# A change to a kernel

A Trainium2 kernel in raw Bass. Each change is traced through the code before it is run; then its result is given, and at the end why.

## The inputs

From the reference program:

~~~python
D_MODEL = 2048
BATCH = 1
SEQ = 256
DEPTH = 2
HEAD_DIM = 128
GRID_W = 64
BLOCK = 128
EPS = 1e-6
A_HEADS = 8
NA_ROWS = 8
NA_COLS = 16
B_Q_HEADS = 8
B_KV_HEADS = 2
AXIAL_THETA = 10000.0
C_Q_HEADS = 12
C_KV_HEADS = 4
C_WINDOW = 128
C_SIDE_BLOCKS = -(-C_WINDOW // BLOCK)
D_DILATIONS = ((128, 1), (512, 4), (2048, 16))
D_GROUPS = len(D_DILATIONS)
D_SLOTS = 4
D_Q_HEADS = D_GROUPS * D_SLOTS
ROPE_THETA = 500000.0
ROPE_DIMS = HEAD_DIM // 4
FFN_HIDDEN = ((-(-8 * D_MODEL // 3)) + 255) // 256 * 256
N_EVEN = (DEPTH + 1) // 2
N_ODD = DEPTH // 2
AB_IN = (3 * A_HEADS + B_Q_HEADS + 2 * B_KV_HEADS) * HEAD_DIM
AB_OUT = (A_HEADS + B_Q_HEADS) * HEAD_DIM
CD_IN = (C_Q_HEADS + 2 * C_KV_HEADS + D_Q_HEADS + 2 * D_SLOTS) * HEAD_DIM
CD_OUT = (C_Q_HEADS + D_SLOTS) * HEAD_DIM
kernel_name = "hybrid_natten_axial_window_dilated_encoder"
_drawn_inputs = setup_inputs
def setup_inputs(seed: int = 0) -> dict:
    key = jax.random.key(seed)
    ks = jax.random.split(key, 20)
    nrm = lambda k, shape, sc: jax.random.normal(k, shape, jnp.float32) * sc
    gain = lambda k, shape: 1.0 + 0.05 * jax.random.normal(k, shape, jnp.float32)
    return {
        "x": nrm(ks[0], (BATCH, SEQ, D_MODEL), 1.0),
        "attn_norm": gain(ks[1], (DEPTH, D_MODEL)),
        "ffn_norm": gain(ks[2], (DEPTH, D_MODEL)),
        "ab_w_in": nrm(ks[3], (N_EVEN, D_MODEL, AB_IN), D_MODEL ** -0.5),
        "ab_w_out": nrm(ks[4], (N_EVEN, AB_OUT, D_MODEL), AB_OUT ** -0.5),
        "a_q_norm": gain(ks[5], (N_EVEN, HEAD_DIM)),
        "a_k_norm": gain(ks[6], (N_EVEN, HEAD_DIM)),
        "a_rpb": nrm(ks[7], (N_EVEN, A_HEADS, 2 * NA_ROWS - 1, 2 * NA_COLS - 1), 0.5),
        "b_q_norm": gain(ks[8], (N_EVEN, HEAD_DIM)),
        "b_k_norm": gain(ks[9], (N_EVEN, HEAD_DIM)),
        "cd_w_in": nrm(ks[10], (N_ODD, D_MODEL, CD_IN), D_MODEL ** -0.5),
        "cd_w_out": nrm(ks[11], (N_ODD, CD_OUT, D_MODEL), CD_OUT ** -0.5),
        "c_q_norm": gain(ks[12], (N_ODD, HEAD_DIM)),
        "c_k_norm": gain(ks[13], (N_ODD, HEAD_DIM)),
        "c_sink": nrm(ks[14], (N_ODD, C_Q_HEADS), 0.5),
        "d_q_norm": gain(ks[15], (N_ODD, HEAD_DIM)),
        "d_k_norm": gain(ks[16], (N_ODD, HEAD_DIM)),
        "w_gate": nrm(ks[17], (DEPTH, D_MODEL, FFN_HIDDEN), D_MODEL ** -0.5),
        "w_up": nrm(ks[18], (DEPTH, D_MODEL, FFN_HIDDEN), D_MODEL ** -0.5),
        "w_down": nrm(ks[19], (DEPTH, FFN_HIDDEN, D_MODEL), FFN_HIDDEN ** -0.5),
    }
def setup_inputs(seed=0):
    import zlib
    import numpy as np
    out = dict(_drawn_inputs(seed))
    spreads = {}
    factors = {'attn_norm': 2.739,
     'a_q_norm': 5.45,
     'a_k_norm': 6.192,
     'b_q_norm': 8.0,
     'b_k_norm': 8.0,
     'c_q_norm': 8.0,
     'c_k_norm': 8.0,
     'c_sink': 8.0,
     'd_q_norm': 8.0,
     'd_k_norm': 8.0}
    for name, (base, spread) in spreads.items():
        noise = np.random.default_rng([zlib.crc32(name.encode()), seed]).standard_normal(out[name].shape)
        drawn = base * np.exp(spread * noise) if base else spread * noise
        out[name] = __import__('jax').numpy.asarray(drawn.astype(out[name].dtype))
    for name, factor in factors.items():
        out[name] = (out[name] * factor).astype(out[name].dtype)
    return out
~~~

## The kernel

This version passes the check below. Parts that the changes do not touch are left out, as marked.

~~~python
from contextlib import ExitStack
import concourse.bass as bass
from concourse import mybir
F32 = mybir.dt.float32
F32R = mybir.dt.float32r
BF16 = mybir.dt.bfloat16
ALU = mybir.AluOpType
ACT = mybir.ActivationFunctionType
AX = mybir.AxisListType
P = 128
SEQ = 256
TOK = SEQ // P
D_MODEL = 2048
FFN = 5632
DH = 128
N = 512
KC = D_MODEL // P
HC = FFN // P
XT = D_MODEL // N
HT = FFN // N
EPS = 1e-6
SCALE = DH ** -0.5
RING = 4
LEAD = RING - 1
UC = 2
KU = KC // UC
DOWN_UNITS = [(k, 2) for k in range(0, 20, 2)] + [(k, 1) for k in range(20, 24)] + [(k, 2) for k in range(24, HC, 2)]
DU = len(DOWN_UNITS)
assert DU % RING == 0 and KU % RING == 0 and sum(n for _, n in DOWN_UNITS) == HC
AB_TILES = [(8, "kv_b", 0), (6, "q_b", 0), (7, "q_b", 4), (0, "q_a", 0), (2, "k_a", 0), (4, "v_a", 0),
            (1, "q_a", 4), (3, "k_a", 4), (5, "v_a", 4)]
CD_TILES = [(8, "k_d", 0), (5, "q_d", 0), (6, "q_d", 4), (7, "q_d", 8), (3, "k_c", 0), (4, "v_c", 0),
            (0, "q_c", 0), (1, "q_c", 4), (2, "q_c", 8), (9, "v_d", 0)]
AB_ITEMS = ([("b", h, 25 + 3 * h, 30 + 3 * h, 32 + 3 * h) for h in range(8)]
            + [("a", h, t, t + 4, t + 6) for h, t in enumerate((50, 53, 56, 59, 72, 73, 74, 75))])
CD_ITEMS = ([("d", s, 43 + 4 * s, 48 + 4 * s, pv) for s, pv in enumerate((82, 83, 84, 87))]
# ... lines 37 to 39 left out
AB_CHUNKS = list(range(8, 16)) + list(range(8))
CD_CHUNKS = list(range(8)) + list(range(12, 16)) + list(range(8, 12))
CHUNK_OF = {"a": 0, "b": 8, "c": 0, "d": 12}
MASK_OF = {"c": 0, "d": 1}
OUT_UNITS = [(n, k) for half in range(2) for n in range(2) for k in range(4 * half, 4 * half + 4)]
OUT_UNITS += [(n, k) for n in range(2, XT) for k in range(KU)]
OUT_END = [max(i for i, (tile, _) in enumerate(OUT_UNITS) if tile == n) for n in range(XT)]
PAIR_UNITS = 2 * KU
# ... lines 48 to 85 left out
    def exp_tick(self, n):
        kind, _, at, *_ = self.items[n]
        return at + (3 if kind == "d" else 2)
    def qk_tick(self, p, after):
        return KU * (p + 1) + after
    def raw_stage(self, p):
        return 3 * (self.qk_rank[p] % 2)
    def block_tick(self, p):
        kind = self.tiles[p][1]
        return self.qk_tick(p, {"q_a": 1, "q_c": 1, "k_c": 3, "k_d": 3}.get(kind, 2))
    def tile_of(self, kind, head):
        for p, (_, k, h0) in enumerate(self.tiles):
            if k == kind and h0 <= head < h0 + 4:
                return p
        raise KeyError((kind, head))
# ... lines 101 to 105 left out
    for layer, (tiles, items, chunks) in enumerate(((AB_TILES, AB_ITEMS, AB_CHUNKS), (CD_TILES, CD_ITEMS, CD_CHUNKS))):
# ... lines 107 to 122 left out
    def __init__(self, eng, sem):
        self.eng, self.sem, self.n = eng, sem, 0
    def then(self, ins):
        self.n += 1
        ins.then_inc(self.sem, 1)
        self.eng.wait_ge(self.sem, self.n)
def encoder(nc, x, attn_gain, ffn_gain, ab_w_in, ab_w_out, a_gain, a_bias, b_gain, cd_w_in, cd_w_out,
            cd_gain, cd_gain_rot, sink, w_gate, w_up, w_down, ident, ident16, masks, axial, partial, out):
    ph, mixers, n_units = plan()
    with ExitStack() as ctx:
        def sb(name, shape, dt=F32, c=ctx):
            return c.enter_context(nc.sbuf_tensor(name, shape, dt))
        def sem(name):
            return ctx.enter_context(nc.semaphore(name))
        psum = ctx.enter_context(nc.psum_tensor("psum", [P, 8, N], F32))
        ACC = [psum[:, 0:2, :], psum[:, 2:4, :]]
        SCORES = 2
        TBANK = 5
        OBANK = 7
        ident_sb = sb("ident_sb", [P, P])
# ... lines 143 to 164 left out
        x_res = sb("x_res", [P, TOK, D_MODEL])
# ... lines 166 to 170 left out
        stage = [sb(f"stage{k}", [P, TOK, N]) for k in range(4)]
# ... lines 172 to 199 left out
            cd_pt = sb("cd_pt", [P, 2, TOK, SEQ], c=cd)
            partial_sb = sb("partial_sb", [P, 4, 2, TOK, 32], c=cd)
            cd_gain_sb = sb("cd_gain_sb", [P, 4, DH], c=cd)
        ht_hi = sb("ht_hi", [P, HC, SEQ], F32R)
        ht_lo = sb("ht_lo", [P, HC, SEQ], F32R)
        cd_rot_sb = sb("cd_rot_sb", [P, 4, 2, 32])
        x_loaded = [sem(f"x_loaded{j}") for j in range(XT)]
        ident_loaded = sem("ident_loaded")
        const_loaded = sem("const_loaded")
        const2_loaded = sem("const2_loaded")
        cd_const_loaded = sem("cd_const_loaded")
        bias_loaded = [sem(f"bias_loaded{k}") for k in range(2)]
        w_loaded = [sem(f"w_loaded{s}") for s in range(RING)]
        hi_ready = sem("hi_ready")
        lo_ready = sem("lo_ready")
# ... lines 215 to 246 left out
        def t_bank(f):
            return psum[:, TBANK + f % 2, :].rearrange("p (c t) -> p c t", c=2)
        def wait_read(eng, *fills):
            for f in fills:
                eng.wait_ge(t_read[f % 2], f // 2 + 1)
        def o_bank():
            return psum[:, OBANK, 0:SEQ]
        def heads_of(s, n):
            return s[:, :, 0:n * DH].rearrange("p t (h d) -> p t h d", d=DH)
        def keys_tensor(kind):
            return {"kv_b": kt_b, "k_a": kt_a, "k_c": kt_c, "k_d": kt_d}[kind]
        def query_tile(kind, h0):
            return {"q_b": qt_b, "q_a": qt_a, "q_c": qt_c, "q_d": qt_d}[kind][:, h0 // 4]
        def query(kind, h, tok):
            return {"a": qt_a, "b": qt_b, "c": qt_c, "d": qt_d}[kind][:, h // 4, tok, h % 4, :]
        def keys(kind, h):
            kt = {"a": kt_a, "b": kt_b, "c": kt_c, "d": kt_d}[kind]
            return kt[:, h // 4, :, :, h % 4, :].rearrange("p a t i -> p t a i")
        def query_scale(m, kind, h):
            return q_scale[:, m.scale_rank[m.tile_of("q_" + kind, h)], :, h % 4]
        def landed_chunk(c):
            return land_sb[:, :, :, c, :].rearrange("p a t i -> p t a i")
        def pt_of(layer, n):
            if layer == 0:
                return ab_pt[:, n % 2]
            return d_pt[:, n] if n < 4 else cd_pt[:, n % 2]
        def residual_use(layer, name, n):
            p = ph[name, layer]
            if name == "down":
                return 0, n + p["a"]
            return (1, p["b"]) if n == 1 else (0, p["a"] + max(n - 1, 0))
        def residual_units(layer, name, n):
            p = ph[name, layer]
            return p["u"] + (OUT_END[n] + 1 if name == "out" else (n + 1) * DU)
        def wait_residual(eng, layer, name, n):
            pair, use = residual_use(layer, name, n)
            eng.wait_ge(acc_free[pair], use * 2 + 2)
        def moved(name, n):
            return name == "out" and isinstance(n, int) and n < 2
        def turn_count(layer, name, n):
            return n + (ph[name, layer]["th"] - 2 * XT) // 2 + 1 - 2 * (layer + 1)
        def split_count(layer, name, half):
            return ph[name, layer]["th"] - 2 * XT + half + 1
        RES = {("out", 0): 0, ("down", 0): XT, ("out", 1): 2 * XT, ("down", 1): 3 * XT}
        LN_OF = {("out", 0): 1, ("down", 0): 2, ("out", 1): 3}
        GAIN_OF = [0, 2, 1, 3]
# ... lines 293 to 295 left out
        block_dram = nc.dram_tensor("block_dram", (P, 4, TOK * 4 * 32), F32, kind="Internal").ap()
        block = ctx.enter_context(nc.Block())
        @block.sync
        def _(sp):
            def load(u, slot, src, c0, n, cols, first=False):
                if not first:
                    sp.wait_ge(lo_ready, u - RING + 1)
                rows = src[c0 * P:(c0 + n) * P, cols].rearrange("(c p) n -> p c n", p=P)
                sp.dma_start(w_raw[:, slot, 0:n, :], rows).then_inc(w_loaded[slot], 16)
            def load_input(j):
                xv = x.rearrange("(t p) n -> p t n", p=P)
                sp.dma_start(x_res[:, :, j * N:(j + 1) * N], xv[:, :, j * N:(j + 1) * N]).then_inc(x_loaded[j], 16)
            def move_blocks(layer, v):
                m = mixers[layer]
                moves = [(m.block_tick(p) + RING + LEAD + 1, p) for p in m.qk_tiles]
                moves += [(KU * len(m.tiles) + OUT_END[n] + RING + LEAD + 1, None) for n in range(2)]
                for i, (at, p) in enumerate(moves):
                    move = m.move0 + i
                    kind = "residual" if p is None else m.tiles[p][1]
                    run = TOK * 32 * (2 if kind == "kv_b" else 4)
                    if v == at:
                        sp.wait_ge(blocks_ready, move + 1)
                        if move:
                            sp.wait_ge(landed, 64 * move)
                        sp.dma_start(block_dram[:, :, 0:run], turn_sb[:, :, 0:run]
                                     ).then_inc(blocks_out, 16)
                    if v == at + 1:
                        sp.wait_ge(blocks_out, 16 * (move + 1))
                        if kind[0] == "k":
                            dst = keys_tensor(kind)[:, m.tiles[p][2] // 4]
                        else:
                            dst = land_sb[:]
                            done = m.finish_rank[p] if p is not None else m.finished + len(m.finish_rank)
                            if done:
                                sp.wait_ge(qk_ready, done)
                            if i == len(moves) - 1:
                                sp.wait_ge(tile_split, split_count(layer, "out", 1))
                        dst = dst.rearrange("p a t c i -> p a (t c i)")
                        for b in range(4):
                            src = block_dram[:, b, 0:run].rearrange("(a j) x -> j a x", a=4)
                            sp.dma_start(dst[32 * b:32 * b + 32], src).then_inc(landed, 64 // 4)
            constants = [(axial_sb[:], axial, const2_loaded), (b_gain_sb[:], b_gain, const2_loaded),
                         (gain_a[:], a_gain, const2_loaded), (sink_sb[:], sink, const2_loaded),
                         (mask_sb[:], masks, const2_loaded), (ident16_sb[:], ident16, const2_loaded),
                         (gain_x[:, 2:4, :], ffn_gain, const2_loaded), (cd_rot_sb[:], cd_gain_rot, const2_loaded),
                         (bias_sb[:, 0], a_bias[0], bias_loaded[0]), (bias_sb[:, 1], a_bias[1], bias_loaded[1])]
            sp.dma_start(ident_sb[:], ident).then_inc(ident_loaded, 16)
            load_input(0)
            for layer in range(2):
                m = mixers[layer]
                for p, (col, _, _) in enumerate(m.tiles):
                    for k in range(KU):
                        u = ph["in", layer]["u"] + KU * p + k
                        if 1 <= u < XT:
                            load_input(u)
                        move_blocks(layer, KU * p + k)
                        load(u, k % RING, w_in[layer], UC * k, UC, slice(col * N, col * N + N), first=u < RING)
                        if RING <= u < RING + len(constants) // 2:
                            for dst, src, loaded in constants[2 * (u - RING):2 * (u - RING) + 2]:
                                sp.dma_start(dst, src).then_inc(loaded, 16)
                for i, (n, k) in enumerate(OUT_UNITS):
                    move_blocks(layer, KU * len(m.tiles) + i)
                    load(ph["out", layer]["u"] + i, i % RING, w_out[layer], m.chunks[UC * k], UC,
                         slice(n * N, n * N + N))
                with sp.Fori(0, HT) as i:
                    for half, w in enumerate((w_gate[layer], w_up[layer])):
                        for k in range(KU):
                            load(i * (2 * KU) + (ph["up", layer]["u"] + half * KU + k), k % RING, w, UC * k, UC,
                                 bass.ds(i * N, N))
                with sp.Fori(0, XT) as n:
                    for k, (c0, nc_) in enumerate(DOWN_UNITS):
                        load(n * DU + (ph["down", layer]["u"] + k), k % RING, w_down[layer], c0, nc_, bass.ds(n * N, N))
        @block.tensor
        def _(pe):
            def unit(u, slot, hi, lo, chunks, pair, use, first, last):
                pe.wait_ge(lo_ready, u + 1)
                for tok in range(TOK):
                    if first:
                        pe.wait_ge(acc_free[pair], use * TOK + (tok + 1 - TOK)) if use_positive(use, tok) else None
                    ts = slice(tok * P, tok * P + P)
                    for c, chunk in enumerate(chunks):
                        acc = ACC[pair][:, tok, :]
                        nc.tensor.matmul(acc, hi[:, chunk, ts], w_hi[:, slot, c, :], start=first and c == 0, stop=False)
                        nc.tensor.matmul(acc, hi[:, chunk, ts], w_lo[:, slot, c, :], start=False, stop=False)
                        end = last and c == len(chunks) - 1
                        mm = nc.tensor.matmul(acc, lo[:, chunk, ts], w_hi[:, slot, c, :], start=False, stop=end)
                    if last and tok == 0:
                        mm.then_inc(acc_done[pair], 1)
                mm.then_inc(unit_used, 1)
            def use_positive(use, tok):
                return not isinstance(use, int) or use > 0
            def wait_t_free(f):
                if f >= 2:
                    wait_read(pe, f - 2)
            def transposes(src, bank):
                for c in range(2):
                    for tok in range(TOK):
                        mm = nc.tensor.transpose(t_bank(bank)[:, c, tok * P:tok * P + P], src(c, tok), ident_sb[:])
                mm.then_inc(t_full, 1)
            def attention(layer, t):
                m = mixers[layer]
                for n, (kind, h, _, at, _) in enumerate(m.items):
                    if t == at:
                        f = m.fill["p", n]
                        pe.wait_ge(probs_ready, m.head0 + n + 1)
                        pe.wait_ge(t_read[0], XT + f)
                        slot = 0 if kind == "d" else n % 3
                        transposes(lambda kt, qt: probs[:, slot, qt, kt * P:kt * P + P], 0)
                for n in m.pv:
                    kind, h, _, _, at = m.items[n]
                    if t == at:
                        r = m.pv_rank[n]
                        pe.wait_ge(t_read[0], XT + m.fill["p", n] + 1)
                        vt = {"a": v_a, "b": v_b, "c": v_c, "d": v_d}[kind]
                        vh = {"a": h, "b": h // 4, "c": h // 3, "d": h}[kind]
                        vp = {"a": m.tile_of("v_a", h) if kind == "a" else 0, "b": 0,
                              "c": m.v_tiles[0], "d": m.v_tiles[-1]}[kind]
                        pe.wait_ge(acc_free[0], TOK * (ph["in", layer]["a"] + vp + 1))
                        if m.head0 + r:
                            pe.wait_ge(ot_ready, m.head0 + r)
                        for kt in range(TOK):
                            mm = nc.tensor.matmul(o_bank(), vt[:, kt, vh * DH:vh * DH + DH],
                                                  pt_of(layer, n)[:, kt, :], start=kt == 0, stop=kt == TOK - 1)
                        mm.then_inc(o_full, 1)
                for n, (kind, h, at, *_) in enumerate(m.items):
                    if t == at:
                        need = {"a": ("k_a", h), "b": ("q_b", h), "c": ("q_c", h), "d": ("q_d", 8 + h)}[kind]
                        p = m.tile_of(*need)
                        pe.wait_ge(qk_ready, m.finish_rank[p] + 1)
                        if kind in "cd" and n in (0, 4):
                            pe.wait_ge(const2_loaded, CONST2)
                        for what, count in m.bank_waits[n].items():
                            pe.wait_ge({"biased": biased, "exp_done": exp_done}[what], count)
                        for g, b in enumerate(m.banks[n]):
                            qh = 4 * g + h
                            kh = {"a": h, "b": h // 4, "c": h // 3, "d": h}[kind]
                            for tok in range(TOK):
                                dst = psum[:, SCORES + b, tok * SEQ:tok * SEQ + SEQ]
                                if kind in "cd":
                                    nc.tensor.matmul(dst, ident16_sb[:], mask_sb[:, MASK_OF[kind] + g, tok, :],
                                                     start=True, stop=False)
                                mm = nc.tensor.matmul(dst, query(kind, qh, tok), keys(kind, kh),
                                                      start=kind in "ab", stop=True)
                        mm.then_inc(l_full, 1)
            def input_transposes(j):
                pe.wait_ge(x_loaded[j], 16)
                for half in range(2):
                    wait_t_free(2 * j + half)
                    transposes(lambda c, tok: x_res[:, tok, (4 * j + 2 * half + c) * P:(4 * j + 2 * half + c + 1) * P],
                               half)
            pe.wait_ge(ident_loaded, 16)
            input_transposes(0)
            for layer in range(2):
                m, pi, po, pu, pd = mixers[layer], *(ph[s, layer] for s in ("in", "out", "up", "down"))
                for p in range(len(m.tiles)):
                    for k in range(KU):
                        t = KU * p + k
                        if layer == 0 and p == 0 and k % 2 == 0 and k // 2 + 1 < XT:
                            input_transposes(k // 2 + 1)
                        if p == 0:
                            if layer == 0:
                                wait_read(pe, k)
                            else:
                                pe.wait_ge(tile_split, split_count(0, "down", k))
                        unit(pi["u"] + t, k % RING, xt_hi, xt_lo, (2 * k, 2 * k + 1), 0, pi["a"] + p, k == 0, k == KU - 1)
                        attention(layer, t)
                for i, (n, k) in enumerate(OUT_UNITS):
                    chunks = m.chunks[2 * k:2 * k + 2]
                    if n == 0:
                        ready = max(m.pv_rank[j] for j, (kind, h, *_) in enumerate(m.items) if CHUNK_OF[kind] + h in chunks)
                        pe.wait_ge(ot_ready, m.head0 + ready + 1)
                    pair, use = residual_use(layer, "out", n)
                    unit(po["u"] + i, i % RING, ht_hi, ht_lo, chunks, pair, use, k == 0, k == KU - 1)
                    if i < PAIR_UNITS:
                        attention(layer, KU * len(m.tiles) + i)
                def up_tile(i, first):
                    for half in range(2):
                        for k in range(KU):
                            if first and half == 0:
                                pe.wait_ge(tile_split, split_count(layer, "out", k))
                            unit(i * (2 * KU) + (pu["u"] + half * KU + k), k % RING, xt_hi, xt_lo, (2 * k, 2 * k + 1),
                                 half, i + (pu["a"] if half == 0 else pu["b"]), k == 0, k == KU - 1)
                up_tile(0, True)
                with pe.Fori(0, HT - 1) as j:
                    up_tile(j + 1, False)
                def down_tile(n, first):
                    for k, (c0, nch) in enumerate(DOWN_UNITS):
                        if first:
                            pe.wait_ge(tile_split, split_count(layer, "up", (c0 + nch - 1) // 2))
                        unit(n * DU + (pd["u"] + k), k % RING, ht_hi, ht_lo, range(c0, c0 + nch), 0, n + pd["a"],
                             k == 0, k == DU - 1)
# ... lines 487 to 490 left out
        def _(act):
            def split(u, slot, n=UC, ring_full=True):
                act.wait_ge(w_loaded[slot], loads(u, slot))
                if ring_full:
                    act.wait_ge(unit_used, u - RING + 1)
                nc.scalar.activation(w_hi[:, slot, 0:n, :], w_raw[:, slot, 0:n, :], ACT.Copy).then_inc(hi_ready, 1)
            def loads(u, slot):
                if isinstance(u, int):
                    return 16 * (u // RING + 1)
                return u * (16 // RING) + 16 - (16 // RING) * slot
            def tok_done(pair, tok, uses, units):
                if tok == 0:
                    act.wait_ge(acc_done[pair], uses)
                else:
                    act.wait_ge(unit_used, units)
            def fill_to_xt(f_count, bank, chunk, gain, gain_col):
                act.wait_ge(t_full, f_count)
                for c in range(2):
                    ins = nc.scalar.activation(chunk_of(xt_hi, chunk, c), t_bank(bank)[:, c, :], ACT.Copy,
                                               scale=gain_of(gain, gain_col, c))
                ins.then_inc(t_hi, 1)
            def chunk_of(t, chunk, c):
                return t[:, bass.ds(chunk + c, 1), :].rearrange("p c t -> p (c t)")
            def gain_of(gain, col, c):
                return gain_x[:, gain, bass.ds(col + c, 1)]
            def residual_ssq(layer, name, n):
                wait_residual(act, layer, name, n)
                act.wait_ge(ssq_done, n + XT * LN_OF[name, layer])
                for tok in range(TOK):
                    ins = nc.scalar.activation(stage[2][:, tok, :], stage[0][:, tok, :], ACT.Square,
                                               accum_out=ssq[:, tok, bass.ds(n, 1)])
                ins.then_inc(ssq_done, 1)
            def residual_hi(layer, name, n):
                gain = GAIN_OF[LN_OF[name, layer]]
                if moved(name, n):
                    act.wait_ge(landed, 64 * (mixers[layer].move0 + len(mixers[layer].qk_tiles) + n + 1))
                else:
                    act.wait_ge(turned, turn_count(layer, name, n))
                for half in range(2):
                    for c in range(2 * half, 2 * half + 2):
                        if moved(name, n):
                            dst = xt_hi[:, n * 4 + c, :].rearrange("p (t a i) -> p t a i", t=TOK, a=4)
                            src = landed_chunk(c)
                        else:
                            dst, src = chunk_of(xt_hi, n * 4, c), turn_sb[:, c, :]
                        ins = nc.scalar.activation(dst, src, ACT.Copy, scale=gain_of(gain, n * 4, c))
                    ins.then_inc(t_hi, 1)
            def store(n):
                dst = out.rearrange("(t p) n -> p t n", p=P)
                for tok in range(TOK):
                    act.wait_ge(acc_free[0], n * 2 + (2 * ph["down", 1]["a"] + tok + 1))
                    act.dma_start(dst[:, tok, bass.ds(n * N, N)], stage[0][:, tok, :]).then_inc(stored, 16)
            def silu(layer, i):
                pu = ph["up", layer]
                for tok in range(TOK):
                    tok_done(0, tok, i + (pu["a"] + 1), i * (2 * KU) + (pu["u"] + KU))
                    ins = nc.scalar.activation(stage[0][:, tok, :], ACC[0][:, tok, :], ACT.Silu,
                                               scale=rstd[:, 2 * layer + 1, tok:tok + 1])
                    ins.then_inc(acc_free[0], 1)
            def hidden_hi(layer, i):
                act.wait_ge(turned, turn_count(layer, "up", i))
                for half in range(2):
                    nc.scalar.activation(ht_hi[:, bass.ds(i * 4 + 2 * half, 2), :], turn_sb[:, 2 * half:2 * half + 2, :],
                                         ACT.Copy).then_inc(t_hi, 1)
            def evacuate(layer, p):
                m, pi = mixers[layer], ph["in", layer]
                _, kind, h0 = m.tiles[p]
                if p == 0:
                    act.wait_ge(rstd_ready, 2 * layer + 1)
                    act.wait_ge(x_stored, RES["out", layer] + 1)
                raw = stage[m.raw_stage(p)] if kind[0] in "qk" else None
                if kind[0] in "qk" and m.qk_rank[p] > 1:
                    act.wait_ge(blocks_ready, m.move0 + m.qk_rank[p] - 1)
                for tok in range(TOK):
                    tok_done(0, tok, pi["a"] + p + 1, pi["u"] + KU * (p + 1))
                    scale = rstd[:, 2 * layer, tok:tok + 1]
                    acc = ACC[0][:, tok, :]
                    if kind == "kv_b":
                        nc.scalar.activation(v_b[:, tok, :], acc[:, 2 * DH:], ACT.Copy, scale=scale)
                        nc.scalar.activation(raw[:, tok, 0:2 * DH], acc[:, 0:2 * DH], ACT.Copy,
                                             scale=scale).then_inc(acc_free[0], 1)
                    elif kind[0] == "v":
                        dst = {"v_a": v_a, "v_c": v_c, "v_d": v_d}[kind][:, tok, h0 * DH:h0 * DH + N]
                        nc.scalar.activation(dst, acc, ACT.Copy, scale=scale).then_inc(acc_free[0], 1)
                    else:
                        nc.scalar.activation(raw[:, tok, :], acc, ACT.Copy, scale=scale).then_inc(acc_free[0], 1)
            def attention(layer, t):
# ... lines 578 to 616 left out
                for n, (kind, h, at, *_) in enumerate(m.items):
                    if t == m.exp_tick(n):
# ... lines 619 to 621 left out
                        for tok in range(TOK):
                            bias, den = negmax[:, s, tok:tok + 1], denom[:, s, tok:tok + 1]
                            if kind == "d":
                                src = psum[:, SCORES:SCORES + 3, tok * SEQ:tok * SEQ + SEQ]
                                ins = nc.scalar.activation(probs[:, :, tok, :], src, ACT.Exp, bias=bias, scale=SCALE,
                                                           accum_out=den)
# ... lines 628 to 630 left out
                            else:
                                src = psum[:, SCORES + banks[0], tok * SEQ:tok * SEQ + SEQ]
                                ins = nc.scalar.activation(probs[:, n % 3, tok, :], src, ACT.Exp, bias=bias,
                                                           scale=query_scale(m, kind, h)[:, tok:tok + 1], accum_out=den)
                        if kind == "c":
                            ins = nc.scalar.activation(sinkexp[:, s, :], negmax[:, s, :], ACT.Exp, bias=sink_sb[:, h:h + 1])
                        ins.then_inc(exp_done, 1)
                        if kind == "a" and h + 2 < 8:
                            act.dma_start(bias_sb[:, h % 2], a_bias[h + 2]).then_inc(bias_loaded[h % 2], 16)
            act.dma_start(gain_x[:, 0:2, :], attn_gain).then_inc(const_loaded, 16)
            act.wait_ge(const_loaded, CONST)
            nc.scalar.activation(table_warm[:], gain_x[:, 0, 0:1], ACT.Exp, scale=0.0)
            def input_hi(j):
                for half in range(2):
                    fill_to_xt(2 * j + half + 1, half, 4 * j + 2 * half, 0, 4 * j + 2 * half)
            def input_ssq(j):
                act.wait_ge(x_loaded[j], 16)
                if j:
                    act.wait_ge(ssq_done, j)
                for tok in range(TOK):
                    ins = nc.scalar.activation(stage[2][:, tok, :], x_res[:, tok, j * N:(j + 1) * N], ACT.Square,
                                               accum_out=ssq[:, tok, j:j + 1])
                ins.then_inc(ssq_done, 1)
            for layer in range(2):
                m, pi, po, pu, pd = mixers[layer], *(ph[s, layer] for s in ("in", "out", "up", "down"))
                for p in range(len(m.tiles)):
                    for k in range(KU):
                        u = pi["u"] + KU * p + k
                        if k == LEAD and p:
                            evacuate(layer, p - 1)
                        if layer == 0 and p == 0 and k % 2 == 0:
                            input_hi(k // 2)
                        split(u, k % RING, ring_full=u >= RING)
                        if layer == 0 and p == 0 and k % 2 == 1:
                            input_ssq(k // 2)
                        attention(layer, KU * p + k - LEAD)
                        if layer == 1 and p == 0 and k == LEAD + 3:
                            residual_hi(0, "down", XT - 1)
                        if layer == 1 and p == 0 and k == LEAD + 2:
                            residual_ssq(0, "down", XT - 1)
                            act.wait_ge(unit_used, pi["u"])
# ... lines 672 to 684 left out
                def up_tile(i, first):
                    for half in range(2):
                        for k in range(KU):
# ... lines 688 to 697 left out
                            if not first and half == 0 and k == LEAD + 3:
                                hidden_hi(layer, i - 1)
                up_tile(0, True)
                with act.Fori(0, HT - 1) as j:
                    up_tile(j + 1, False)
                def down_tile(n, first):
                    for k, (_, nch) in enumerate(DOWN_UNITS):
# ... lines 705 to 713 left out
                        elif k == LEAD + 1:
                            store(n - 1)
                down_tile(0, True)
                with act.Fori(0, XT - 1) as j:
                    down_tile(j + 1, False)
            store(XT - 1)
            act.wait_ge(stored, 16 * TOK * (XT + 1))
        @block.vector
        def _(dve):
            step = Steps(dve, dve_step)
            def split(u, slot, n=UC):
                dve.wait_ge(hi_ready, u + 1)
                nc.vector.tensor_tensor(w_lo[:, slot, 0:n, :], w_raw[:, slot, 0:n, :],
                                        w_hi[:, slot, 0:n, :].bitcast(F32), ALU.subtract).then_inc(lo_ready, 1)
            def tok_done(pair, tok, uses, units):
                if tok == 0:
                    dve.wait_ge(acc_done[pair], uses)
                else:
                    dve.wait_ge(unit_used, units)
            def fill_to_xt(hi_count, bank, chunk, gain, gain_col):
                dve.wait_ge(t_hi, hi_count)
                for c in range(2):
                    hi = xt_hi[:, bass.ds(chunk + c, 1), :].rearrange("p c t -> p (c t)")
                    lo = xt_lo[:, bass.ds(chunk + c, 1), :].rearrange("p c t -> p (c t)")
                    ins = nc.vector.scalar_tensor_tensor(out=lo, in0=t_bank(bank)[:, c, :],
                                                         scalar=gain_x[:, gain, bass.ds(gain_col + c, 1)],
                                                         in1=hi.bitcast(F32), op0=ALU.mult, op1=ALU.subtract)
                ins.then_inc(t_read[bank], 1)
            def residual_add(layer, name, n):
                if (name, layer) == ("down", 1):
                    dve.wait_ge(x_stored, RES[name, layer] + 1)
                    dve.wait_ge(stored, n * (16 * TOK) + 16 * TOK)
                else:
                    dve.wait_ge(x_stored, n + (RES[name, layer] + 1))
                    dve.wait_ge(ssq_done, n + XT * LN_OF[name, layer])
                if name == "out" and isinstance(n, int) and 1 <= n <= 2:
                    dve.wait_ge(blocks_ready, mixers[layer].move0 + len(mixers[layer].qk_tiles) + n)
                pair, use = residual_use(layer, name, n)
                for tok in range(TOK):
                    tok_done(pair, tok, use + 1, residual_units(layer, name, n))
                    ins = nc.vector.tensor_tensor(stage[0][:, tok, :], ACC[pair][:, tok, :],
                                                  x_res[:, tok, bass.ds(n * N, N)], ALU.add)
                    ins.then_inc(acc_free[pair], 1)
# ... lines 757 to 771 left out
            def residual_blocks(layer, n):
                m = mixers[layer]
                wait_residual(dve, layer, "out", n)
                blocks(m.move0 + len(m.qk_tiles) + n, stage[0], 4)
# ... lines 776 to 795 left out
            def mean_square(ln):
                dve.wait_ge(ssq_done, XT * (ln + 1))
                nc.vector.tensor_reduce(msq[:], ssq[:], AX.X, ALU.add).then_inc(msq_ready, 1)
            def hidden(layer, i):
                pu = ph["up", layer]
                dve.wait_ge(acc_free[0], i * 2 + (2 * pu["a"] + 2))
                for tok in range(TOK):
                    tok_done(1, tok, i + (pu["b"] + 1), (i + 1) * (2 * KU) + pu["u"])
                    ins = nc.vector.scalar_tensor_tensor(out=stage[1][:, tok, :], in0=ACC[1][:, tok, :],
                                                         scalar=rstd[:, 2 * layer + 1, tok:tok + 1],
                                                         in1=stage[0][:, tok, :], op0=ALU.mult, op1=ALU.mult)
                    ins.then_inc(acc_free[1], 1)
            def hidden_lo(layer, i):
                dve.wait_ge(turned, turn_count(layer, "up", i))
                for half in range(2):
                    dve.wait_ge(t_hi, i * 2 + (ph["up", layer]["th"] + half + 1))
                    cs = bass.ds(i * 4 + 2 * half, 2)
                    ins = nc.vector.tensor_tensor(ht_lo[:, cs, :], turn_sb[:, 2 * half:2 * half + 2, :],
                                                  ht_hi[:, cs, :].bitcast(F32), ALU.subtract)
                    ins.then_inc(tile_split, 1)
# ... lines 816 to 829 left out
            def rotate_partial(which, dst, n1, n0, n2):
                cos = partial_sb[:, which, 0].unsqueeze(2).broadcast_to([P, TOK, 4, 32])
                nc.vector.tensor_tensor(n1, n2, cos, ALU.mult)
                for s in range(2):
                    sin = partial_sb[:, which, 1, :, 16 * s:16 * s + 16].unsqueeze(2).broadcast_to([P, TOK, 4, 16])
                    ins = nc.vector.tensor_tensor(n0[:, :, :, 16 * s:16 * s + 16], n2[:, :, :, 16 - 16 * s:32 - 16 * s],
                                                  sin, ALU.mult)
                step.then(ins)
                step.then(nc.vector.tensor_tensor(dst, n0, n1, ALU.add))
# ... lines 839 to 849 left out
            def head_squares(layer, q, nh):
                dve.wait_ge(sq_ready, mixers[layer].qk0 + q + 1)
                if mixers[layer].qk0 + q:
                    dve.wait_ge(hrstd_ready, TOK * (mixers[layer].qk0 + q))
                for tok in range(TOK):
                    nc.vector.tensor_reduce(head_ssq[:, tok:tok + 1, 0:nh], heads_of(stage[1], nh)[:, tok:tok + 1], AX.X,
                                            ALU.add).then_inc(hssq_ready, 1)
            def scale_heads(layer, q, dst, src):
                nh = dst.shape[2]
                for tok in range(TOK):
                    dve.wait_ge(hrstd_ready, TOK * (mixers[layer].qk0 + q) + tok + 1)
                    r = head_rstd[:, tok, 0:nh].unsqueeze(2).broadcast_to([P, nh, DH])
                    ins = nc.vector.tensor_tensor(dst[:, tok], src[:, tok], r, ALU.mult)
                step.then(ins)
# ... lines 864 to 915 left out
            def attention(layer, t):
# ... lines 917 to 930 left out
                for n, (kind, h, at, *_) in enumerate(m.items):
                    s = n % 4
                    if t == at + 1:
# ... lines 934 to 957 left out
                        else:
                            b = m.banks[n][0]
                            src = psum[:, SCORES + b, :].rearrange("p (t k) -> p t k", t=TOK)
                            step.then(nc.vector.tensor_reduce(rowmax[:, s], src, AX.X, ALU.max))
                        if kind == "d":
# ... lines 963 to 977 left out
                        step.then(nc.vector.reciprocal(rdenom[:, s], denom[:, s]))
                        slot = 0 if kind == "d" else n % 3
                        for tok in range(TOK):
                            ins = nc.vector.tensor_scalar(probs[:, slot, tok, :], probs[:, slot, tok, :],
                                                          rdenom[:, s, tok:tok + 1], None, ALU.mult)
                        ins.then_inc(probs_ready, 1)
            def input_lo(j):
                for half in range(2):
                    fill_to_xt(2 * j + half + 1, half, 4 * j + 2 * half, 0, 4 * j + 2 * half)
            for layer in range(2):
                m, pi, po, pu, pd = mixers[layer], *(ph[s, layer] for s in ("in", "out", "up", "down"))
                for p in range(len(m.tiles)):
                    for k in range(KU):
                        if layer == 1 and p == 0 and k == LEAD - 1:
                            residual_add(0, "down", XT - 1)
                        if layer == 0 and p == 0 and k % 2 == 0:
                            input_lo(k // 2)
                        split(pi["u"] + KU * p + k, k % RING)
                        if layer == 0 and p == 0 and k == KU - 1:
                            mean_square(0)
                        attention(layer, KU * p + k - LEAD)
                        if layer == 1 and p == 0 and LEAD - 1 <= k < LEAD + 3:
                            turn(0, "down", XT - 1, k - LEAD + 1)
                        if layer == 0 and p == 1 and k == 0:
                            dve.wait_ge(const2_loaded, CONST2)
# ... lines 1003 to 1075 left out
        def _(pool):
            step = Steps(pool, pool_step)
            step.then(nc.gpsimd.memset(minus_half[:], -0.5))
            nc.gpsimd.sem_inc(x_stored, 1)
            nc.gpsimd.sem_inc(stored, 16 * TOK)
            def norm_rstd(ln):
                pool.wait_ge(msq_ready, ln + 1)
                step.then(nc.gpsimd.tensor_scalar(msq_eps[:], msq[:], 1.0 / D_MODEL, EPS, ALU.mult, ALU.add))
                nc.gpsimd.tensor_tensor(rstd[:, ln], msq_eps[:], minus_half[:, 0:TOK], ALU.pow).then_inc(rstd_ready, 1)
            def head_rstds(layer):
                m = mixers[layer]
                for q, p in enumerate(m.qk_tiles):
                    nh = 2 if m.tiles[p][1] == "kv_b" else 4
                    for tok in range(TOK):
                        pool.wait_ge(hssq_ready, TOK * (m.qk0 + q) + tok + 1)
                        mean, eps, dst = 1.0 / DH, EPS, head_rstd[:, tok, 0:nh]
                        if p in m.scale_rank:
                            mean, eps, dst = 1.0, DH * EPS, q_scale[:, m.scale_rank[p], tok]
                        step.then(nc.gpsimd.tensor_scalar(head_eps[:, tok, 0:nh], head_ssq[:, tok, 0:nh], mean, eps,
                                                          ALU.mult, ALU.add))
                        nc.gpsimd.tensor_tensor(dst, head_eps[:, tok, 0:nh], minus_half[:, 0:nh],
                                                ALU.pow).then_inc(hrstd_ready, 1)
            def keep_residual(layer, name):
                if name == "out":
                    for n in range(XT):
                        wait_residual(pool, layer, name, n)
                        nc.gpsimd.tensor_copy(x_res[:, :, n * N:n * N + N], stage[0][:]).then_inc(x_stored, 1)
                    return
                with pool.Fori(0, XT) as n:
                    wait_residual(pool, layer, name, n)
                    nc.gpsimd.tensor_copy(x_res[:, :, bass.ds(n * N, N)], stage[0][:]).then_inc(x_stored, 1)
            norm_rstd(0)
            head_rstds(0)
            keep_residual(0, "out")
            norm_rstd(1)
            keep_residual(0, "down")
            norm_rstd(2)
            head_rstds(1)
            keep_residual(1, "out")
            norm_rstd(3)
def rope_tables(pos, dims, theta):
    import numpy as np
    half = dims // 2
    inv = np.exp((-np.log(theta) * np.arange(half) * (2.0 / dims))).astype(np.float32)
    ang = (pos.astype(np.float32)[:, None] * inv[None, :]).astype(np.float32).astype(np.float64)
    cos, sin = np.cos(ang), np.sin(ang)
    return (np.concatenate([cos, cos], 1).astype(np.float32), np.concatenate([-sin, sin], 1).astype(np.float32))
def kernel(**inputs):
# ... lines 1124 to 1128 left out
    cols, rows_n, kr, win = 64, SEQ // 64, min(8, SEQ // 64), 16
    pos = np.arange(SEQ)
    def bcast(v):
        return np.ascontiguousarray(np.broadcast_to(v[None], (P,) + v.shape))
    def by_partition(t):
        return np.ascontiguousarray(np.moveaxis(t.reshape(TOK, P, *t.shape[1:]), 0, 1))
# ... lines 1135 to 1176 left out
    for name, v in arrays.items():
        feeds[f"in_{name}"] = np.ascontiguousarray(v)
        args.append(nc.dram_tensor(f"in_{name}", v.shape, mb.dt.from_np(v.dtype), kind="ExternalInput").ap())
    out = nc.dram_tensor("out", (SEQ, D_MODEL), mb.dt.float32, kind="ExternalOutput").ap()
# ... lines 1181 to 1184 left out
~~~

## The check

Each version is built for the chip and then run in the instruction-level simulator with its race detector on. The run must end, and the outputs must be finite and agree with the reference within bounds. A version can fail by a data race, a semaphore race, a deadlock, NaN or inf, wrong values, a read of memory that it has not written, or a refusal by the build. The simulator fills memory that was never written with NaN and refuses most reads of bytes that still belong to an earlier tile.

## Change 1, to the kernel above

~~~diff
--- before.py
+++ after.py
@@ -26,6 +26,7 @@
 KU = KC // UC
 DOWN_UNITS = [(k, 2) for k in range(0, 20, 2)] + [(k, 1) for k in range(20, 24)] + [(k, 2) for k in range(24, HC, 2)]
 DU = len(DOWN_UNITS)
+WARM = 10
 assert DU % RING == 0 and KU % RING == 0 and sum(n for _, n in DOWN_UNITS) == HC
 AB_TILES = [(8, "kv_b", 0), (6, "q_b", 0), (7, "q_b", 4), (0, "q_a", 0), (2, "k_a", 0), (4, "v_a", 0),
             (1, "q_a", 4), (3, "k_a", 4), (5, "v_a", 4)]
@@ -203,8 +204,9 @@
         ht_hi = sb("ht_hi", [P, HC, SEQ], F32R)
         ht_lo = sb("ht_lo", [P, HC, SEQ], F32R)
         cd_rot_sb = sb("cd_rot_sb", [P, 4, 2, 32])
-        x_loaded = [sem(f"x_loaded{j}") for j in range(XT)]
+        x_loaded = [sem(f"x_loaded{h}") for h in range(KU)]
         ident_loaded = sem("ident_loaded")
+        warm_ready = sem("warm_ready")
         const_loaded = sem("const_loaded")
         const2_loaded = sem("const2_loaded")
         cd_const_loaded = sem("cd_const_loaded")
@@ -302,9 +304,10 @@
                     sp.wait_ge(lo_ready, u - RING + 1)
                 rows = src[c0 * P:(c0 + n) * P, cols].rearrange("(c p) n -> p c n", p=P)
                 sp.dma_start(w_raw[:, slot, 0:n, :], rows).then_inc(w_loaded[slot], 16)
-            def load_input(j):
+            def load_input(h):
+                cols = slice(h * UC * P, (h + 1) * UC * P)
                 xv = x.rearrange("(t p) n -> p t n", p=P)
-                sp.dma_start(x_res[:, :, j * N:(j + 1) * N], xv[:, :, j * N:(j + 1) * N]).then_inc(x_loaded[j], 16)
+                sp.dma_start(x_res[:, :, cols], xv[:, :, cols]).then_inc(x_loaded[h], 16)
             def move_blocks(layer, v):
                 m = mixers[layer]
                 moves = [(m.block_tick(p) + RING + LEAD + 1, p) for p in m.qk_tiles]
@@ -339,14 +342,13 @@
                          (mask_sb[:], masks, const2_loaded), (ident16_sb[:], ident16, const2_loaded),
                          (gain_x[:, 2:4, :], ffn_gain, const2_loaded), (cd_rot_sb[:], cd_gain_rot, const2_loaded),
                          (bias_sb[:, 0], a_bias[0], bias_loaded[0]), (bias_sb[:, 1], a_bias[1], bias_loaded[1])]
-            sp.dma_start(ident_sb[:], ident).then_inc(ident_loaded, 16)
             load_input(0)
             for layer in range(2):
                 m = mixers[layer]
                 for p, (col, _, _) in enumerate(m.tiles):
                     for k in range(KU):
                         u = ph["in", layer]["u"] + KU * p + k
-                        if 1 <= u < XT:
+                        if 1 <= u < KU:
                             load_input(u)
                         move_blocks(layer, KU * p + k)
                         load(u, k % RING, w_in[layer], UC * k, UC, slice(col * N, col * N + N), first=u < RING)
@@ -437,27 +439,30 @@
                                 mm = nc.tensor.matmul(dst, query(kind, qh, tok), keys(kind, kh),
                                                       start=kind in "ab", stop=True)
                         mm.then_inc(l_full, 1)
-            def input_transposes(j):
-                pe.wait_ge(x_loaded[j], 16)
-                for half in range(2):
-                    wait_t_free(2 * j + half)
-                    transposes(lambda c, tok: x_res[:, tok, (4 * j + 2 * half + c) * P:(4 * j + 2 * half + c + 1) * P],
-                               half)
+            def input_transposes(h):
+                pe.wait_ge(x_loaded[h], 16)
+                wait_t_free(h)
+                transposes(lambda c, tok: x_res[:, tok, (2 * h + c) * P:(2 * h + c + 1) * P], h % 2)
+            pe.wait_ge(warm_ready, 1)
+            blank = stage[3][:, 0, :].bitcast(BF16)
+            for _ in range(WARM):
+                nc.tensor.matmul(psum[:, OBANK, :], blank[:, 0:P], blank[:, 0:N], start=True, stop=True)
             pe.wait_ge(ident_loaded, 16)
             input_transposes(0)
+            input_transposes(1)
             for layer in range(2):
                 m, pi, po, pu, pd = mixers[layer], *(ph[s, layer] for s in ("in", "out", "up", "down"))
                 for p in range(len(m.tiles)):
                     for k in range(KU):
                         t = KU * p + k
-                        if layer == 0 and p == 0 and k % 2 == 0 and k // 2 + 1 < XT:
-                            input_transposes(k // 2 + 1)
                         if p == 0:
                             if layer == 0:
                                 wait_read(pe, k)
                             else:
                                 pe.wait_ge(tile_split, split_count(0, "down", k))
                         unit(pi["u"] + t, k % RING, xt_hi, xt_lo, (2 * k, 2 * k + 1), 0, pi["a"] + p, k == 0, k == KU - 1)
+                        if layer == 0 and p == 0 and k + 2 < KU:
+                            input_transposes(k + 2)
                         attention(layer, t)
                 for i, (n, k) in enumerate(OUT_UNITS):
                     chunks = m.chunks[2 * k:2 * k + 2]
@@ -637,14 +642,15 @@
                         ins.then_inc(exp_done, 1)
                         if kind == "a" and h + 2 < 8:
                             act.dma_start(bias_sb[:, h % 2], a_bias[h + 2]).then_inc(bias_loaded[h % 2], 16)
+            act.dma_start(ident_sb[:], ident).then_inc(ident_loaded, 16)
             act.dma_start(gain_x[:, 0:2, :], attn_gain).then_inc(const_loaded, 16)
             act.wait_ge(const_loaded, CONST)
             nc.scalar.activation(table_warm[:], gain_x[:, 0, 0:1], ACT.Exp, scale=0.0)
-            def input_hi(j):
-                for half in range(2):
-                    fill_to_xt(2 * j + half + 1, half, 4 * j + 2 * half, 0, 4 * j + 2 * half)
+            def input_hi(h):
+                fill_to_xt(h + 1, h % 2, 2 * h, 0, 2 * h)
             def input_ssq(j):
-                act.wait_ge(x_loaded[j], 16)
+                for h in (2 * j, 2 * j + 1):
+                    act.wait_ge(x_loaded[h], 16)
                 if j:
                     act.wait_ge(ssq_done, j)
                 for tok in range(TOK):
@@ -658,11 +664,15 @@
                         u = pi["u"] + KU * p + k
                         if k == LEAD and p:
                             evacuate(layer, p - 1)
-                        if layer == 0 and p == 0 and k % 2 == 0:
-                            input_hi(k // 2)
+                        if u == 0:
+                            input_hi(0)
                         split(u, k % RING, ring_full=u >= RING)
-                        if layer == 0 and p == 0 and k % 2 == 1:
-                            input_ssq(k // 2)
+                        if u == 0:
+                            input_hi(1)
+                        if layer == 0 and p == 0 and k >= 2:
+                            input_hi(k)
+                        if layer == 0 and 7 <= u < 7 + XT:
+                            input_ssq(u - 7)
                         attention(layer, KU * p + k - LEAD)
                         if layer == 1 and p == 0 and k == LEAD + 3:
                             residual_hi(0, "down", XT - 1)
@@ -721,6 +731,7 @@
         @block.vector
         def _(dve):
             step = Steps(dve, dve_step)
+            nc.vector.memset(stage[3][:, 0, :], 0.0).then_inc(warm_ready, 1)
             def split(u, slot, n=UC):
                 dve.wait_ge(hi_ready, u + 1)
                 nc.vector.tensor_tensor(w_lo[:, slot, 0:n, :], w_raw[:, slot, 0:n, :],
@@ -981,19 +992,22 @@
                             ins = nc.vector.tensor_scalar(probs[:, slot, tok, :], probs[:, slot, tok, :],
                                                           rdenom[:, s, tok:tok + 1], None, ALU.mult)
                         ins.then_inc(probs_ready, 1)
-            def input_lo(j):
-                for half in range(2):
-                    fill_to_xt(2 * j + half + 1, half, 4 * j + 2 * half, 0, 4 * j + 2 * half)
+            def input_lo(h):
+                fill_to_xt(h + 1, h % 2, 2 * h, 0, 2 * h)
             for layer in range(2):
                 m, pi, po, pu, pd = mixers[layer], *(ph[s, layer] for s in ("in", "out", "up", "down"))
                 for p in range(len(m.tiles)):
                     for k in range(KU):
                         if layer == 1 and p == 0 and k == LEAD - 1:
                             residual_add(0, "down", XT - 1)
-                        if layer == 0 and p == 0 and k % 2 == 0:
-                            input_lo(k // 2)
+                        if layer == 0 and p == 0 and k == 0:
+                            input_lo(0)
                         split(pi["u"] + KU * p + k, k % RING)
-                        if layer == 0 and p == 0 and k == KU - 1:
+                        if layer == 0 and p == 0 and k == 0:
+                            input_lo(1)
+                        if layer == 0 and p == 0 and k >= 2:
+                            input_lo(k)
+                        if layer == 0 and p == 1 and k == 2:
                             mean_square(0)
                         attention(layer, KU * p + k - LEAD)
                         if layer == 1 and p == 0 and LEAD - 1 <= k < LEAD + 3:
~~~

### Trace

1. The diff, hunk by hunk.
- `WARM = 10`: a module constant.
- `x_loaded` becomes 8 semaphores, and `warm_ready` is new.
- `load_input(h)` moves 256 columns of `x_res` and increments `x_loaded[h]`.
- The SP `ident` load goes away, and `load_input(u)` now runs for u = 1..7.
- PE: `input_transposes(h)` does one fill in bank `h % 2`. Ten matmuls of `blank` (`stage[3]` as BF16) go to PSUM bank 7. Fills 0 and 1 are transposed up front, and fill k+2 after `unit` k.
- ACT: `ident` is loaded from its queue. `input_hi(h)` does one fill. `input_ssq(j)` waits on two semaphores and moves to u = 7..10.
- DVE: a memset of `stage[3][:, 0, :]`, `input_lo(h)` with one fill, and `mean_square(0)` at p = 1, k = 2.

2. Input slices. `UC * P` is 256, so h = 0 covers columns 0:256, h = 3 covers 768:1024 and h = 7 covers 1792:2048. Together they tile 2048. The transposes read `(2 * h + c) * P`, so h = 7 with c = 1 reads 1920:2048, inside slice 7. `input_ssq(3)` reads 1536:2048 after waiting on `x_loaded[6]` and `x_loaded[7]`. Each semaphore gets a single DMA increment of 16, so the full count means that all the data landed. Every read lies within a slice that was waited for.

3. Can the SP queue starve PE? `load_input(h)` stands after `load(h - 1)`. For h = 7, `load(6)` waits `lo_ready` >= 3, which needs DVE splits 0..2. For h = 5, `load(4)` waits for 1. PE wants slice 7 only after `unit` 5, which already needs `lo_ready` 6. SP is therefore not behind a wait that PE's own wait for the slice holds up.

4. First trips over PE, ACT and DVE. PE issues T(0) in bank 5 and T(1) in bank 6, with `wait_t_free` skipping f < 2. ACT runs hi(0) (`t_full` >= 1), split 0, hi(1) (`t_full` >= 2), split 1, split 2, hi(2). DVE runs lo(0) (`t_hi` >= 1), split 0, lo(1) (`t_hi` >= 2), split 1, split 2, lo(2). PE `unit` 0 needs `t_read[0]` >= 1 and `lo_ready` >= 1. Both come from DVE before it needs anything beyond T(1). T(2) then waits `t_read[0]` >= 1, which has been met, and ACT hi(2) can proceed.

5. Middle trip, k = 4. ACT split(4) waits `unit_used` >= 1, given by unit 0. hi(4) waits `t_full` >= 5, so T(4), which follows unit 2. Unit 2 needs `lo_ready` 3 and `t_read[0]` >= 2, from DVE split 2 and lo(2), and lo(2) needs `t_hi` 3 from hi(2). That work is all earlier, so no cycle forms here.

6. Last trip, k = 7. T(7) follows unit 5. Unit 5 needs `lo_ready` 6 and `t_read[1]` >= 3, from lo(5). T(7) itself waits `t_read[1]` >= (5 // 2) + 1 = 3. hi(7) then brings `t_hi` to 8, and lo(7) brings `t_read[1]` to 4. Unit 7 waits for exactly 4. The guard `k + 2 < KU` stops at k = 5, so T(0)..T(7) each occur once.

7. Are the totals that later code counts on unchanged? `t_full`, `t_hi` and the two `t_read` semaphores end at 8, 8 and 4 each. Attention's `t_read[0] >= XT + f` starts from 4, and fills 0, 2, 4, 6 give 4. The bank of fill h was `half`, equal to `h % 2`, so the parity agrees.

8. PSUM bank conflicts in the fills. DVE reads bank `h % 2` only after `t_hi`, so after ACT's read of it. PE rewrites it only after `t_read`. ACT's next read is in the other bank. The Trainium skill's PSUM page makes any two engines on one bank and quadrant an error. These waits separate all three pairings.

9. Moved sums of squares. ACT calls `input_ssq` at u = 7, 8, 9, 10. `evacuate(0, 0)` stands at u = 11 and waits `rstd_ready` >= 1. DVE reaches `mean_square(0)` after split(10), which needs `hi_ready` 11. ACT gives that before `input_ssq(3)`, and neither needs a later unit. ACT split(10) waits `unit_used` >= 7, which unit 6 gives. Unit 8 blocks on `acc_free[0]`, but only split(12) needs `unit_used` 9, and it comes after the evacuation. Of the other engines' work, Pool's `norm_rstd(0)` waits only for `msq_ready`. The chain ends without a loop.

10. Does the later `stage[2]` scratch meet another user? The first evacuation is at u = 11, and `qk_tick` of tile 0 is at least 8, which is ACT and DVE step u = 11. Printed work on heads therefore begins after the last `input_ssq`. Between two calls ACT waits `ssq_done` >= j. The DVE lines after `const2_loaded` at p = 1, k = 0 are left out, as are the bodies of `attention`, and nothing printed puts them on `stage[2]`, `ssq` or `msq`.

11. Readers of `x_res` that relied on the early waits. `residual_add(0, "out", n)` waits `ssq_done` >= n + 4, and every input sum precedes that on ACT, after all eight `x_loaded` waits. Pool overwrites `x_res` after `acc_free` from those adds, which follow the PE units, and so the transposes. Order is carried through.

12. The warm matmuls' operands. The memset writes 512 fp32 words per partition, 2048 bytes. `blank` as BF16 holds 1024 elements, and the matmuls read 0:128 and 0:512, at most 1024 bytes. The stationary operand is 128 by 128, the moving one 128 by 512, and the output is 512 fp32, exactly one bank. That is within the TensorE limits. PE waits `warm_ready` >= 1, attached to the memset itself, so the bytes are zeros, written before the read.

13. Is bank 7 safe? The accumulators hold 0..3, the transposes 5 and 6. No engine reads the warm result. The next printed writer is the PV matmul on `o_bank()` with `start=kt == 0`, on PE too. The skill's tensor page says that matmuls start and complete in program order. `start=True` overwrites, so no value survives from the warm-up into a sum.

14. Who rewrites `stage[3]`? `raw_stage` gives 3 for odd `qk_rank`, first tile p = 1, evacuated by ACT at u = 19. Its wait on `acc_done[0]` is met by a PE matmul later than all ten warm reads, and those follow the memset. An earlier DVE writer among left-out lines would still stand after `t_hi` waits, which follow `t_full` from PE. Both the read and the memset are covered.

15. `ident` now comes from the ACT queue. It is a plain DMA into SBUF with increment 16, and PE waits `ident_loaded` >= 16 before T(0). ACT issues it before any wait. `const_loaded` stays a separate semaphore with the same DMA. The change in queue removes no ordering that a reader used.

16. Weighing. Five semaphores are added with no new buffer, and no count changed its total. The riskiest new access is the BF16 read of `stage[3]` against its reuse, closed by `pe.wait_ge(warm_ready, 1)` and `tok_done`. The next is the moved `input_ssq` scratch, ordered by ACT's waits on `ssq_done` as far as printed. The remaining doubt sits in left-out DVE lines at p = 1 and in the narrowing `bitcast`. The forecast is a pass.

Verdict before the run: it passes the check (chance of passing: 88 in 100).

### Result

The version passed the check.

## Why change 1 passed

A near version deadlocked:

~~~text
DeadlockException: Deadlock detected!
simulate(): machine quiescent with 64 timeline(s) still parked — deadlock:
  core 0 I-11821: parked on SemWait { wait: SyncWait { sync_type: semaphore, id: 134, ant_name: Some("msq_ready"), wait_mode: sem_ge_imm, wait_value: Some(1), wait_reg: None }, receive_overhead_ns: 35 }
  core 0 I-1454: parked on SemWait { wait: SyncWait { sync_type: semaphore, id: 124, ant_name: Some("acc0_free"), wait_mode: sem_ge_imm, wait_value: Some(1), wait_reg: None }, receive_overhead_ns: 29 }
[cut]
~~~

From that version to this one:

~~~diff
--- before.py
+++ after.py
@@ -1008,5 +1008,5 @@
                         if layer == 0 and p == 0 and k >= 2:
                             input_lo(k)
-                        if layer == 0 and p == 1 and k == 3:
+                        if layer == 0 and p == 1 and k == 2:
                             mean_square(0)
                         attention(layer, KU * p + k - LEAD)
~~~

The place that could most easily have broken is `mean_square(0)`, now at `p == 1 and k == 2`. It waits `ssq_done` >= 4, and the fourth increment comes from `input_ssq(3)`, issued on ACT at u = 10 after `split(10)`. DVE reaches it after its own split of unit 10, which needs `hi_ready` >= 11. ACT gives that before `evacuate(0, 0)`, which stands ahead of `split(11)` and waits `rstd_ready` >= 1. `if layer == 0 and p == 1 and k == 2:` is therefore the latest DVE tick that works.

In the near version, at `k == 3`, DVE must first finish split 11, waiting `hi_ready` >= 12. Only ACT's `split(11)` gives the twelfth increment, and it is behind the evacuation. The evacuation waits for Pool's `norm_rstd(0)`, and Pool waits for `msq_ready` from the `mean_square(0)` that DVE has not reached. The message shows the wait on `msq_ready` for 1, and `acc0_free` for 1, which is likely PE's first unit of tile 1 waiting for the evacuation. The ACT and DVE waits are in the cut part, so the cycle itself comes from the code. The rule is the code's: each queue runs in order, and a wait must be met by work not behind it.

The trace in hindsight. Step 9 decided it: it put `evacuate(0, 0)` at u = 11, `mean_square(0)` after the split of 10 with `hi_ready` 11, and `input_ssq(3)` before both. It did not say that one tick later closes the cycle. Recounted waits, banks and bytes agree with the code. Steps 10 and 14 partly rested on left-out DVE lines. The pass settles in the simulator the doubt about those lines and about the BF16 `bitcast` of `stage[3]`; it settles nothing about the chip.

To carry over. When a reduction is moved later in one engine's stream, find the first wait elsewhere that depends on its result, and check that the splits in front of the reduction need nothing issued behind that wait.
